# A change to a kernel

A Trainium2 kernel in raw Bass. Each change is traced through the code before it is run; then its result is given, and at the end why.

## The inputs

From the reference program:

~~~python
D_MODEL = 1024
BATCH = 1
SEQ = 512
DEPTH = 2
DEC_BATCH = 8
DEC_SEQ = 4
PAST_LEN = 4096
PAGE_SIZE = 128
N_MIXERS = 2
N_GLA = (DEPTH + 1) // 2
N_HGRN = DEPTH // 2
CHUNK = 64
GLA_HEADS = 4
GLA_KEY_DIM = D_MODEL // 2
GLA_VAL_DIM = D_MODEL
GLA_DK = GLA_KEY_DIM // GLA_HEADS
GLA_DV = GLA_VAL_DIM // GLA_HEADS
GLA_GATE_RANK = 16
GLA_GATE_NORM = 16.0
HGRN_EXPAND = 128
HGRN_HEADS = D_MODEL // HGRN_EXPAND
HGRN_F_DIM = D_MODEL
HGRN_I_DIM = D_MODEL
HGRN_DF = HGRN_F_DIM // HGRN_HEADS
HGRN_DI = HGRN_I_DIM // HGRN_HEADS
D_FF = 2816
PLE_DIM = 256
RMS_EPS = 1e-6
kernel_name = 'hybrid_gla_hgrn2_macaron_step'
_drawn_inputs = setup_inputs
def setup_inputs(seed: int = 0) -> dict:
    key = jax.random.key(seed)
    ks = iter(jax.random.split(key, 40))
    nrm = lambda shape, scale: jax.random.normal(next(ks), shape, jnp.float32) * scale
    gain = lambda shape: 1.0 + nrm(shape, 0.02)
    D = D_MODEL
    gla_in_w = 2 * GLA_KEY_DIM + 2 * GLA_VAL_DIM + GLA_GATE_RANK
    hgrn_in_w = 2 * HGRN_F_DIM + 2 * HGRN_I_DIM
    return {
        'x_prompt': nrm((BATCH, SEQ, D), 1.0),
        'x_sample': nrm((DEC_BATCH, DEC_SEQ, D), 1.0),
        'state_gla': nrm((N_GLA, DEC_BATCH, GLA_HEADS, GLA_DK, GLA_DV), 0.5),
        'state_hgrn': nrm((N_HGRN, DEC_BATCH, HGRN_HEADS, HGRN_DF, HGRN_DI), 0.5),
        'p_prompt': nrm((DEPTH, BATCH, SEQ, PLE_DIM), 1.0),
        'p_sample': nrm((DEPTH, DEC_BATCH, DEC_SEQ, PLE_DIM), 1.0),
        'ffn1_norm': gain((DEPTH, D)),
        'ffn1_w_gu': nrm((DEPTH, D, 2 * D_FF), D ** -0.5),
        'ffn1_w_down': nrm((DEPTH, D_FF, D), D_FF ** -0.5),
        'mix_norm': gain((DEPTH, D)),
        'gla_w_in': nrm((N_GLA, D, gla_in_w), D ** -0.5),
        'gla_w_gk_up': nrm((N_GLA, GLA_GATE_RANK, GLA_KEY_DIM), GLA_GATE_RANK ** -0.5),
        'gla_b_gk': nrm((N_GLA, GLA_KEY_DIM), 0.1),
        'gla_gn': gain((N_GLA, GLA_DV)),
        'gla_w_out': nrm((N_GLA, GLA_VAL_DIM, D), GLA_VAL_DIM ** -0.5),
        'hgrn_w_in': nrm((N_HGRN, D, hgrn_in_w), D ** -0.5),
        'hgrn_gn': gain((N_HGRN, HGRN_DI)),
        'hgrn_w_out': nrm((N_HGRN, HGRN_I_DIM, D), HGRN_I_DIM ** -0.5),
        'hgrn_lower_bounds': nrm((DEPTH, HGRN_F_DIM), 0.1),
        'ffn2_norm': gain((DEPTH, D)),
        'ffn2_w_gu': nrm((DEPTH, D, 2 * D_FF), D ** -0.5),
        'ffn2_w_down': nrm((DEPTH, D_FF, D), D_FF ** -0.5),
        'ple_norm': gain((DEPTH, D)),
        'ple_w_gate': nrm((DEPTH, D, D), D ** -0.5),
        'ple_w_proj': nrm((DEPTH, PLE_DIM, D), PLE_DIM ** -0.5),
        'final_norm': gain((D,)),
    }
def setup_inputs(seed=0):
    import zlib
    import numpy as np
    out = dict(_drawn_inputs(seed))
    spreads = {}
    factors = {'ffn1_norm': 3.729,
     'gla_gn': 15.034,
     'hgrn_gn': 57.296,
     'ffn2_norm': 6.566,
     'ple_norm': 64.0,
     'final_norm': 7.773}
    for name, (base, spread) in spreads.items():
        noise = np.random.default_rng([zlib.crc32(name.encode()), seed]).standard_normal(out[name].shape)
        drawn = base * np.exp(spread * noise) if base else spread * noise
        out[name] = __import__('jax').numpy.asarray(drawn.astype(out[name].dtype))
    for name, factor in factors.items():
        out[name] = (out[name] * factor).astype(out[name].dtype)
    return out
~~~

## The kernel

This version passes the check below. Parts that the changes do not touch are left out, as marked.

~~~python
from contextlib import ExitStack
import concourse.bass as bass
from concourse import mybir
ALU = mybir.AluOpType
ACT = mybir.ActivationFunctionType
F32 = mybir.dt.float32
F32R = mybir.dt.float32r
U32 = mybir.dt.uint32
P = 128
D = 1024
KT_D = D // P
T_PROMPT = 512
N_SEQ, T_SEQ = 8, 4
T_SAMPLE = N_SEQ * T_SEQ
T = T_PROMPT + T_SAMPLE
HALF = T // 2
# ... lines 17 to 41 left out
LASTTILE = T - P
# ... lines 43 to 79 left out
        self.feat0 = [0, 9, 17, 29][gi]
# ... lines 81 to 85 left out
        self.norm = 1 if self.gla else 5
# ... lines 87 to 107 left out
def build(nc, a, o):
    with ExitStack() as ctx:
        _build(nc, a, o, ctx)
def _build(nc, a, o, ctx):
    def sb(name, shape, dt=F32, where=ctx):
        return where.enter_context(nc.sbuf_tensor(name, shape, dt))
    ps = ctx.enter_context(nc.psum_tensor("ps", [P, 8, 512], F32))
    psf = ps[:].rearrange("p b n -> p (b n)")
    H = sb("h_resid", [P, KT_D, T])
    UH = sb("u_high", [P, KT_D, T], F32R)
    UL = sb("u_low", [P, KT_D, T], F32R)
    RAW = sb("w_raw", [P, RING, UNIT])
# ... lines 120 to 126 stand in the diff
    SEL = sb("sample_rows", [P, 2, T_SAMPLE])
    vecs = sb("vectors", [P, VROWS])
    lbd = sb("lbd", [P, 6, KT_D])
    consts = sb("consts", [P, 2])
# ... lines 131 to 136 stand in the diff
    DECS = sb("decay_seq", [P, 4, N_SEQ])
    with ExitStack() as region:
        HH = sb("hid_high", [P, NF, T], F32R, region)
        HL = sb("hid_low", [P, NF, T], F32R, region)
    with ExitStack() as region:
        sb("al6_free", [P, NF * T - 4 * 512 - 8 * KH * HALF], F32, region)
        SUM = sb("w_sums", [P, 4, 512], F32, region)
        TD = sb("u_diffs", [P, 4, 2, KH * HALF], F32R, region)
        HID = sb("hidden", [P, NF, T], F32, region)
    with ExitStack() as region:
        sb("al7_free", [P, NF * T - 8 * KH * HALF], F32, region)
        TDF = sb("u_diffs_full", [P, 4, 2, KH * HALF], F32, region)
    with ExitStack() as region:
        sb("al8_free", [P, 2 * NF * T - 5 * D], F32, region)
        XIN = sb("x_tok", [P, 5, D], F32, region)
    with ExitStack() as region:
        YF = sb("y_feat", [P, KT_D, T], F32, region)
        YT = sb("y_tok", [P, 5, D], F32, region)
    with ExitStack() as region:
# ... lines 156 to 161 left out
    with ExitStack() as region:
        OHB = sb("o_high_b", [P, 4, T], F32R, region)
    with ExitStack() as region:
# ... lines 165 to 175 left out
    with ExitStack() as region:
        for nm, w in (("al_q", 4 * T), ("al_k", 4 * T), ("al_g", 4 * T), ("al_v", 5 * VCOLS), ("al_at", 16 * P),
                      ("al_ats", 4 * T_SAMPLE), ("al_og", KT_D * T)):
            sb(nm, [P, w], F32, region)
# ... lines 180 to 183 left out
    with ExitStack() as region:
        for nm, w in (("al3_q", 4 * T), ("al3_k", 4 * T), ("al3_g", 4 * T), ("al3_v", 5 * VCOLS), ("al3_at", 16 * P),
                      ("al3_ats", 4 * T_SAMPLE)):
            sb(nm, [P, w], F32, region)
        OL = sb("o_low", [P, KT_D, T], F32R, region)
    with ExitStack() as region:
        sb("al2_q", [P, 4 * T], F32, region)
        ORS = sb("head_rstd", [P, 4, T], F32, region)
    with ExitStack() as region:
        for nm, w in (("al4_q", 4 * T), ("al4_k", 4 * T), ("al4_g", 4 * T), ("al4_v", 5 * VCOLS)):
            sb(nm, [P, w], F32, region)
        OHA = sb("o_high_a", [P, 4, T], F32R, region)
    with ExitStack() as region:
        for nm, w in (("al5_q", 4 * T), ("al5_k", 4 * T), ("al5_g", 4 * T), ("al5_v", 5 * VCOLS)):
            sb(nm, [P, w], F32, region)
# ... lines 199 to 202 left out
        return 2 * (e % 4) + e // 4 if e < 8 else 8
    gn = vecs[:, ROW_GN:ROW_GN + 3]
    bgk = vecs[:, ROW_BGK:ROW_BGK + 4]
# ... lines 206 to 212 stand in the diff
        "gd_ln k_made gate_made q_made kt_zero wup_zero k0_made diff_made ek_made eq_made kt_made qt_made lvl_mm lvl_out "
        "diag_mm diag_out sdiag_out slvl_out chunk_exp qin_made ksuf_made ksuf_exp kdec_made dec_made "
        "kd_turned kds_turned vec_turned vec_made kd_out u_mm s_made kmask_made us_mm snew_made o_mm os_mm "
# ... lines 216 to 221 left out
    def pair(b):
        return ps[:, b:b + 2, 0:HALF]
# ... lines 224 to 254 left out
    def sample_of(t, gr, h):
        t0 = gr.NH * T_PROMPT + h * T_SAMPLE
# ... lines 257 to 277 left out
    def p_sample_col(kt):
        return HALF + 32 + kt * T_SAMPLE
    T3, T2, T1, T4 = range(4)
    S3, S1, S2, S4 = range(4)
    P7 = ssq[:, 0:HALF]
# ... lines 283 to 293 left out
        return per * (NK * F + k) + i
    def prod_no(F, k, i):
# ... lines 296 to 302 stand in the diff
    block = ctx.enter_context(nc.Block())
    @block.sync
    def _(sp):
# ... lines 306 to 350 left out
        def store_states(gr):
# ... lines 352 to 354 left out
            sp.dma_start(out_p[0, 0, gr.h0:gr.h0 + gr.NH].rearrange("h k v -> k h v"),
                         ST[:, 3, :].rearrange("p (h v) -> p h v", h=gr.NH)).then_inc(s["out_state"], 16)
            for half in range(2):
                sp.wait_ge(s["snew_made"], N_SEQ * gr.gi + 4 * half + 4)
                for h in range(gr.NH):
                    sp.dma_start(out_s[0, 4 * half:4 * half + 4, gr.h0 + h].rearrange("b k v -> k b v"),
                                 S0[:, 4 * half:4 * half + 4, h * gr.V:(h + 1) * gr.V]).then_inc(s["out_state"], 16)
# ... lines 362 to 386 left out
        def ple(l):
            n = START["ple", l]
            for i, m in enumerate(PLE_ORDER):
# ... lines 390 to 394 left out
                if i == 3:
                    sp.wait_ge(s["h_done"], 8 * (4 * l + 3) + 8)
# ... lines 397 to 411 left out
        sp.wait_ge(s["out_state"], 16 * N_STATE[4])
    @block.tensor
    def _(pe):
# ... lines 415 to 419 left out
        def products(slot, nk, k0, kt_total, bank, xh, xl, m0=0, kw=P, before=None, w0=0, cut=HALF, read=None):
            for k in range(nk):
# ... lines 422 to 424 left out
                for part, (wk, x) in enumerate((("h", xh), ("h", xl), ("l", xh))):
                    for hf, (t0, t1) in enumerate(((0, cut), (cut, T))):
                        mm = pe.matmul(ps[:, bank + hf, 0:t1 - t0], weights(slot, w0 + k, wk, m0, P, kw),
                                       x[:, kk - w0, t0:t1],
# ... lines 429 to 432 left out
        def wait_u(e):
            def before(kk):
                pe.wait_ge(s["u_done"], 8 * e + kk + 1)
            return before
        def vectors():
            pe.wait_ge(s["const_dma"], 16 * (N_VEC_LOADS - 1))
            pe.wait_ge(s["h_done"], 8)
# ... lines 440 to 455 stand in the diff
            down = base + UP_UNITS
            def chunk(f):
                bank = 4 * f
                if f == 0 and e == 0:
                    pe.wait_ge(s["h_done"], 5)
                elif f == 0:
# ... lines 462 to 475 stand in the diff
                    if e == 0 and f == 1 and up == 0:
                        pe.wait_ge(s["vec_made"], 2)
            def block_of(x, kh, th):
                return lambda k: x[:, kh * KH + k, th * HALF:(th + 1) * HALF]
            def diff(t):
                return [lambda k, p=p: TD[:, t, p, k * HALF:(k + 1) * HALF] for p in range(2)]
            def product(h, xh, xl, bank, start):
                for k in range(KH):
                    for part, (w, x) in enumerate(((WH, xh), (WH, xl), (WL, xh))):
                        mm = pe.matmul(ps[:, bank, 0:HALF], half_slot(w, base, h)[:, k * P:(k + 1) * P], x(k),
# ... lines 486 to 523 left out
            def down_tile(i, m4, first):
                if first:
                    pe.wait_ge(s["prod_out"], nth(F, 4, NK - 2 if m4 < 2 else NK - 1, 4))
                else:
                    pe.wait_ge(s["h_done"], 8 * (e + 1) + m4 + 1)
                for u, (k0, k1) in enumerate(DOWN_KT):
# ... lines 530 to 541 left out
        def feature_tile(gr, j, n):
            e = gr.norm
            b = gr.feat_bank(j)
            if j < 2 and gr.g == 0:
# ... lines 546 to 553 stand in the diff
                if gr.g == 1:
                    pe.wait_ge(s["snew_made"], N_SEQ * gr.gi)
                    pe.wait_ge(s["var_ln"], 2 * gr.gi)
                else:
                    pe.wait_ge(s["feat_out"], gr.feat0 + 1)
            elif j == gr.nfeat + 1:
                pe.wait_ge(s["v_out"], 5 * gr.gi + 2)
            elif j == gr.nfeat + 2:
                pe.wait_ge(s["v_out"], 5 * gr.gi + 5)
# ... lines 563 to 568 stand in the diff
            elif gr.g == 1 and j == 1:
                pe.wait_ge(s["var_ln"], 2 * gr.gi - 1)
            unit_ready(n)
# ... lines 572 to 578 stand in the diff
            for j in range(gr.nfeat):
                feature_tile(gr, j, n)
                n += 1
# ... lines 582 to 598 left out
        def values(gr, u, n):
            unit_ready(n)
            for c in range(5):
                t0 = c * P if c < 4 else LASTTILE
                if u == 0 and c == 0:
                    pe.wait_ge(s["feat_out"], gr.feat0 + gr.nfeat + 1)
# ... lines 605 to 616 left out
        def diagonal(gr):
            gi = gr.gi
            pe.wait_ge(s["feat_out"], gr.feat0 + gr.nfeat)
# ... lines 620 to 662 left out
        def gk(gr, heads):
            for h in heads:
                if h == 0:
                    pe.wait_ge(s["w_gkup_in"], 16)
                pe.wait_ge(s["feat_out"], gr.feat0 + (1, 2, 4, 5)[h])
# ... lines 668 to 671 left out
        def mix(gr):
# ... lines 673 to 688 left out
            pe.wait_ge(s["feat_out"], gr.feat0 + gr.nfeat + 2)
# ... lines 690 to 703 left out
            pe.wait_ge(s["feat_out"], gr.feat0 + gr.nfeat + 4)
# ... lines 705 to 764 left out
        def out_proj(l):
# ... lines 766 to 788 left out
            for m in range(2, KT_D):
# ... lines 790 to 792 left out
                else:
                    pe.wait_ge(s["h_done"], 8 * e + {2: 1, 3: 2, 4: 3, 6: 4, 7: 4}[m])
# ... lines 795 to 803 left out
        def ple(l):
            n = START["ple", l]
            e = 4 * l + 3
            for i, m in enumerate(PLE_ORDER):
                unit_ready(n + i)
                if m is not None:
                    if m == 0:
                        pe.wait_ge(s["h_done"], 8 * e + 6)
                    elif 2 <= m < 6:
                        pe.wait_ge(s["p_out"], 8 * l + m + 3)
                    elif m >= 6:
                        pe.wait_ge(s["ple_t"], 8 * l + m - 3)
# ... lines 816 to 822 stand in the diff
                        for c in range(4):
                            turn_chunk(ps[:, 6 + kt, c * P:(c + 1) * P], PIN[:, c, kt * P:(kt + 1) * P], c)
# ... lines 825 to 830 stand in the diff
                            pe.wait_ge(s["p_lo"], 2 * l + 2)
                            pe.wait_ge(s["rstd_done"], e + 1)
# ... lines 833 to 838 left out
        def turn(src, m, bank):
            for c in range(4):
# ... lines 841 to 847 stand in the diff
        pe.wait_ge(s["x_in"], 16)
        for m in range(KT_D):
# ... lines 850 to 856 left out
            if m >= 4:
                pe.wait_ge(s["h_done"], m - 3)
            turn(XIN, m, 2 * (m % 4)).then_inc(s["x_turned"], 1)
# ... lines 860 to 879 left out
        pe.wait_ge(s["ssq_added"], 8 * 8 + 7)
        for i, sums in enumerate((ssq, tU)):
            if i:
                pe.wait_ge(s["sq_done"], 8 * 8 + 8)
            pe.wait_ge(s["ssq_turned"], i + 1)
            for c in range(5):
                cols = P if c < 4 else T_SAMPLE
                t0 = (2 * i + c // 2) * P
# ... lines 888 to 890 left out
        mm.then_inc(s["norm_mm"], 1)
        for c in range(3, 5):
            if c == 3:
                pe.wait_ge(s["ln_done"], N_LN)
# ... lines 895 to 900 left out
    def _(act):
        def high(n):
# ... lines 903 to 910 left out
            act.activation(WH[:, slot, :], RAW[:, slot, :], ACT.Copy).then_inc(s["hi_made"], 1)
        def square_out(e, m):
            act.wait_ge(s["h_done"], 8 * e + m + 1)
            act.wait_ge(s["ssq_added"], 8 * e + m - 1)
            act.activation((tG, tU)[m % 2][:, :], H[:, m, :], ACT.Square).then_inc(s["sq_done"], 1)
        def scaled_out(m):
            act.activation(YF[:, m, :], H[:, m, :], ACT.Copy, scale=gain_of(8, m)).then_inc(s["y_even"], 1)
            act.wait_ge(s["y_even"], m + 1)
            act.activation(odd_chunks(YF[:, m, :]), odd_chunks(H[:, m, :], -1), ACT.Copy, scale=gain_of(8, m))\
               .then_inc(s["y_made"], 1)
        def high_out(e, m):
            act.activation(UH[:, m, :], H[:, m, :], ACT.Copy, scale=gain_of(e, m)).then_inc(s["uh_done"], 1)
        def tile_out(e, m, mc):
            act.wait_ge(s["h_done"], m + (8 * e + 1))
            if not isinstance(m, int) or 8 * e + m >= 2:
                act.wait_ge(s["ssq_added"], m + (8 * e - 1))
            if not isinstance(m, int):
                act.wait_ge(s["pool_const"], 1)
            if e < 8:
                act.activation(flat_of(UH, m), flat_of(H, m), ACT.Copy,
                               scale=gain_of(e, m)).then_inc(s["uh_done"], 1)
            act.activation((tG, tU)[mc % 2][:, :], flat_of(H, m), ACT.Square).then_inc(s["sq_done"], 1)
        def gain_of(e, m):
            return gains[:, gain_row(e), m:m + 1] if isinstance(m, int) else \
# ... lines 935 to 943 stand in the diff
            if by_token:
                act.activation(rstdT[:, :], rstdT[:, :], ACT.Exp, scale=-0.5)
            act.activation(rstd[:, :], rstd[:, :], ACT.Exp, scale=-0.5).then_inc(s["rstd_done"], 1)
        def ffn(F):
# ... lines 948 to 957 left out
            def high_rows(k):
                g = wait_raw(k, 0)
                wait_free(k, "P2", 0)
                act.activation(half_slot(WH, base, 0, 2), RAW[:, g, :], ACT.Copy).then_inc(s["sum_hi"], 1)
            def high_sum2(k):
                wait_free(k, "P6", 2)
                act.wait_ge(s["sums_made"], nth(F, 3, k, 2))
                act.activation(half_slot(WH, base, 4), SUM[:, S2, :], ACT.Copy).then_inc(s["sum_hi"], 1)
            def high_sums(k):
                wait_free(k, "P5", 1)
                act.wait_ge(s["sums_made"], nth(F, 3, k, 1))
                act.activation(half_slot(WH, base, 2, 2), SUM[:, S3:S1 + 1, :].rearrange("p i n -> p (i n)"), ACT.Copy)\
                   .then_inc(s["sum_hi"], 1)
            def high_corner(k):
                u = wait_raw(k, 1)
                wait_free(k, "P4", 3)
                act.activation(half_slot(WH, base, 6), RAW[:, u, 512:1024], ACT.Copy).then_inc(s["sum_hi"], 1)
            def high_sum4(k):
                wait_free(k, "P3", 2)
                act.wait_ge(s["sums_made"], nth(F, 3, k, 3))
                act.activation(half_slot(WH, base, 5), SUM[:, S4, :], ACT.Copy).then_inc(s["sum_hi"], 1)
            def part_copy(k, i):
# ... lines 980 to 983 left out
                act.activation(ps[:, b + 1, 0:HALF], ps[:, b, 0:HALF], ACT.Copy).then_inc(s["part_copied"], 1)
            def part7(k):
# ... lines 986 to 988 left out
                act.activation(P7, ps[:, 4 * (k % 2) + 3, 0:HALF], ACT.Copy).then_inc(s["part_copied"], 1)
            def up_out(f):
# ... lines 991 to 993 left out
                act.wait_ge(s["pool_const"], 1)
                act.activation(halves(tU[:, :]), pair(4 * f + 2), ACT.Copy, scale=-1.0).then_inc(s["up_evicted"], 1)
            def silu(f):
# ... lines 997 to 1000 left out
                act.activation(tG[:, :], tG[:, :], ACT.Silu).then_inc(s["silu_done"], 1)
            def hid_high(f):
# ... lines 1003 to 1007 left out
                act.activation(HH[:, f, :], HID[:, f, :], ACT.Copy).then_inc(s["hid_hi"], 1)
            high(base + 2)
            high(base + 3)
            for i in range(KH):
                act.wait_ge(s["h_done"], 8 * e + i + 1)
                act.activation(SUM[:, i, 0:HALF], H[:, i, 0:HALF], ACT.Copy, scale=gain_of(e, i)).then_inc(s["b11_made"], 1)
# ... lines 1014 to 1019 left out
            for i, (t, sign) in enumerate(((T1, -1.0), (T2, -1.0), (T3, 1.0), (T4, -1.0))):
                act.wait_ge(s["diff_u"], 16 * F + 4 * i + 4)
                act.activation(TD[:, t, 0, :], TDF[:, t, 1, :], ACT.Copy, scale=sign).then_inc(s["diff_hi"], 1)
# ... lines 1023 to 1107 left out
        def queries(gr, h0, h1):
            act.wait_ge(s["feat_out"], gr.feat0 + 4 + h1)
# ... lines 1110 to 1113 left out
        def values_out(gr, tiles):
            act.wait_ge(s["mm_units"], gr.v_unit + 4)
            act.wait_ge(s["rstd_done"], gr.norm + 1)
# ... lines 1117 to 1124 left out
        def level_queries(gr, l):
# ... lines 1126 to 1130 left out
            elif gi:
                act.wait_ge(s["out_state"], 16 * N_STATE[gi])
# ... lines 1133 to 1172 left out
        def gate_end(gr):
# ... lines 1174 to 1182 left out
            act.activation(ex, ex, ACT.Ln, bias=consts[:, 1:2]).then_inc(s["gd_ln"], 1)
            act.wait_ge(s["kx_made"], k)
            act.activation(kk, kk, ACT.Exp).then_inc(s["k_made"], 1)
        def log_sigmoid_tail(gr, x):
# ... lines 1187 to 1193 left out
            act.activation(ex, ex, ACT.Ln, bias=consts[:, 1:2]).then_inc(s["gate_ln"], 1)
        def mix(gr):
# ... lines 1196 to 1213 left out
            act.wait_ge(s["feat_out"], gr.feat0 + gr.nfeat + 4)
# ... lines 1215 to 1217 left out
            act.activation(SQ, ps[:, 2:4, :], ACT.Copy).then_inc(s["sq_out"], 1)
# ... lines 1219 to 1230 left out
            if gr.g == 1:
                act.wait_ge(s["og_made"], 2 * gi)
                act.wait_ge(s["og_made_p"], 2 * gi)
                for j in (0, 2):
                    act.activation(OHA[:, j:j + 2, :], OG[:, j:j + 2, :], ACT.Copy).then_inc(s["out_hi"], 1)
# ... lines 1236 to 1239 left out
            act.activation(ORS[:, 0:NH, T_PROMPT:T], ps[:, 1, P:P + NH * T_SAMPLE].rearrange("p (h t) -> p h t", h=NH),
                           ACT.Ln, bias=consts[:, 0:1], scale=1.0 / gr.V).then_inc(s["var_ln"], 1)
# ... lines 1242 to 1244 left out
        def out_high(l):
            for j in range(4):
# ... lines 1247 to 1249 left out
                act.activation(OHB[:, j, :], OG[:, 4 + j, :], ACT.Copy).then_inc(s["out_hi"], 1)
# ... lines 1251 to 1256 left out
        def ple(l):
# ... lines 1258 to 1262 left out
            for i, m in enumerate(PLE_ORDER):
# ... lines 1264 to 1266 left out
                if m == 0:
                    norm(e)
                    for kt in range(2):
                        act.wait_ge(s["p_feat"], 2 * (2 * l + kt + 1))
                        act.activation(PH[:, kt, :], PT[:, kt, :], ACT.Copy).then_inc(s["p_hi"], 1)
# ... lines 1272 to 1287 left out
            if l == 0:
                next_high((KT_D - 2,))
                act.wait_ge(s["mm_units"], n + len(PLE_ORDER))
                act.wait_ge(s["h_done"], 8 * (e + 1) + KT_D)
# ... lines 1292 to 1305 left out
        act.wait_ge(s["pool_const"], 1)
        def x_out(m):
            act.wait_ge(s["x_turned"], m + 1)
            act.wait_ge(s["h_done"], m)
            act.activation(H[:, m, :], psf[:, 1024 * (m % 4):1024 * (m % 4) + T], ACT.Copy).then_inc(s["h_done"], 1)
        def square(c):
            rows = P if c < 4 else T_SAMPLE
            x = XIN[0:rows, c, :]
            act.activation(x, x, ACT.Square, accum_out=rstdT[0:rows, c:c + 1]).then_inc(s["sq_done"], 4 if c == 4 else 1)
        def square_sums(c):
            rows = P if c < 4 else T_SAMPLE
            turn = mirror if c % 2 else ident
            act.activation(tG[0:rows, c * P:c * P + rows], turn[0:rows, 0:rows], ACT.Copy, scale=rstdT[0:rows, c:c + 1])\
               .then_inc(s["ssq_added"], 4 if c == 4 else 1)
        for m in range(KT_D):
# ... lines 1321 to 1324 left out
            act.wait_ge(s["h_done"], m + 1)
# ... lines 1326 to 1328 left out
        def token_sums():
# ... lines 1330 to 1332 left out
            act.wait_ge(s["sq_done"], 8)
            for c in range(5):
                square_sums(c)
        def lower_bounds():
# ... lines 1337 to 1341 left out
            act.activation(lbd[:, 5, :], lbd[:, 2, :], ACT.Ln, bias=consts[:, 1:2]).then_inc(s["lb_c"], 1)
# ... lines 1343 to 1353 left out
        act.wait_ge(s["norm_mm"], 9)
        act.activation(rstdT[:, 0:4], ps[:, 6, 0:4], ACT.Ln, bias=consts[:, 0:1], scale=1.0 / D).then_inc(s["ln_done"], 1)
        act.activation(rstdT[0:T_SAMPLE, 4:5], ps[0:T_SAMPLE, 6, 4:5], ACT.Ln, bias=consts[0:T_SAMPLE, 0:1], scale=1.0 / D)\
           .then_inc(s["ln_done"], 1)
        act.wait_ge(s["ln_done"], N_LN)
        act.activation(rstdT[:, 0:4], rstdT[:, 0:4], ACT.Exp, scale=-0.5).then_inc(s["rstd_done"], 1)
        act.activation(rstdT[0:T_SAMPLE, 4:5], rstdT[0:T_SAMPLE, 4:5], ACT.Exp, scale=-0.5).then_inc(s["rstd_done"], 1)
        act.wait_ge(s["rstd_done"], 10)
        for c in (1, 3):
            act.wait_ge(s["y_turned"], c + 1)
            act.activation(YT[:, c, :], psf[:, 1024 * c:1024 * c + D], ACT.Copy, scale=rstdT[:, c:c + 1]).then_inc(s["y_out_a"], 1)
    @block.vector
    def _(dve):
        def low(n):
            slot = n % RING
            dve.wait_ge(s["hi_made"], n + 1)
            dve.tensor_tensor(WL[:, slot, :], RAW[:, slot, :], WH[:, slot, :].bitcast(F32), ALU.subtract)\
               .then_inc(s["lo_made"], 1)
# ... lines 1372 to 1377 stand in the diff
            dve.wait_ge(s["uh_done"], m + (8 * e + 1))
            sc = gains[:, gain_row(e), m:m + 1] if isinstance(m, int) else gains[:, gain_row(e), bass.ds(m, 1)]
            dve.scalar_tensor_tensor(out=flat_of(UL, m), in0=flat_of(H, m), scalar=sc,
                                     in1=flat_of(UH, m).bitcast(F32), op0=ALU.mult, op1=ALU.subtract)\
               .then_inc(s["u_done"], 1)
        def ffn(F):
            base, e = START["ffn", F], 2 * F
            t1, t2 = slice(0, HALF), slice(HALF, T)
            def gate_out(f):
# ... lines 1387 to 1389 left out
                dve.wait_ge(s["rstd_done"], e + 1)
                dve.tensor_tensor(halves(tG[:, :]), pair(4 * f), halves(rstd[:, :]), ALU.mult).then_inc(s["tg_done"], 1)
            def diffs():
                def td(t, i):
                    return TDF[:, t, 1, i * HALF:(i + 1) * HALF]
                for i in range(KH):
# ... lines 1396 to 1401 stand in the diff
                                             in1=td(T1, i), op0=ALU.mult, op1=ALU.subtract).then_inc(s["diff_u"], 1)
                for i in range(KH):
                    dve.wait_ge(s["diff_u"], 16 * F + 4 + i + 1)
                    dve.tensor_tensor(td(T3, i), td(T2, i), SUM[:, i, 0:HALF], ALU.subtract).then_inc(s["diff_u"], 1)
                for i in range(KH):
                    dve.scalar_tensor_tensor(out=td(T4, i), in0=H[:, KH + i, t1], scalar=gains[:, gain_row(e), KH + i:KH + i + 1],
                                             in1=td(T2, i), op0=ALU.mult, op1=ALU.subtract).then_inc(s["diff_u"], 1)
            def diff_low(i, t, sign):
                dve.wait_ge(s["diff_u"], 16 * F + 16)
                dve.wait_ge(s["diff_hi"], 4 * F + i + 1)
                dve.scalar_tensor_tensor(out=TD[:, t, 1, :], in0=TDF[:, t, 1, :], scalar=sign,
                                         in1=TD[:, t, 0, :].bitcast(F32), op0=ALU.mult, op1=ALU.subtract)\
                   .then_inc(s["diff_lo"], 1)
            def sums(k):
# ... lines 1416 to 1447 left out
            def out11(k):
                dve.wait_ge(s["hid_mul"], NF * F + PLAIN + k)
                dve.wait_ge(s["prod_mm"], prod_no(F, k, "P2"))
                dve.tensor_tensor(tG[:, t1], ps[:, 4 * (k % 2), 0:HALF], rstd[:, t1], ALU.mult).then_inc(s["prod_out"], 1)
            def out22(k):
# ... lines 1453 to 1455 left out
                dve.tensor_tensor(tU[:, t2], ps[:, b + 1, 0:HALF], P7, ALU.add).then_inc(s["prod_out"], 1)
            def out21(k):
                b = 4 * (k % 2)
                dve.wait_ge(s["prod_mm"], prod_no(F, k, "P4"))
                dve.tensor_tensor(tU[:, t1], ps[:, b + 2, 0:HALF], P7, ALU.add).then_inc(s["prod_out"], 1)
            def out12(k):
                dve.wait_ge(s["prod_mm"], prod_no(F, k, "P3"))
                dve.tensor_tensor(tG[:, t2], ps[:, 4 * (k % 2) + 1, 0:HALF], rstd[:, t2], ALU.mult).then_inc(s["prod_out"], 1)
            def last_hidden():
# ... lines 1465 to 1467 left out
                dve.tensor_tensor(HID[:, NF - 1, :], tG[:, :], tU[:, :], ALU.mult).then_inc(s["hid_mul"], 1)
            def hid_low(f):
                dve.wait_ge(s["hid_hi"], NF * F + f + 1)
                dve.tensor_tensor(HL[:, f, :], HID[:, f, :], HH[:, f, :].bitcast(F32), ALU.subtract).then_inc(s["hid_done"], 1)
# ... lines 1472 to 1528 left out
            for m in range(KT_D):
# ... lines 1530 to 1537 left out
                dve.tensor_tensor(tile_of(H, m), pair(b), tile_of(H, m), ALU.add).then_inc(s["h_done"], 1)
                tile_low(e + 1, m)
        def feature_out(gr, j, n, dst, scale=None):
            dve.wait_ge(s["mm_units"], n + 1)
            dve.wait_ge(s["rstd_done"], gr.norm + 1)
            src = pair(gr.feat_bank(j))
            if scale is None:
                dve.tensor_tensor(halves(dst), src, halves(rstd[:, :]), ALU.mult).then_inc(s["feat_out"], 1)
            else:
                dve.scalar_tensor_tensor(out=halves(dst), in0=src, scalar=scale, in1=halves(rstd[:, :]),
                                         op0=ALU.mult, op1=ALU.mult).then_inc(s["feat_out"], 1)
        def head_out(gr, j, n, t, h, scale):
            dve.wait_ge(s["mm_units"], n + 1)
            dve.wait_ge(s["rstd_done"], gr.norm + 1)
# ... lines 1552 to 1558 left out
            ins.then_inc(s["feat_out"], 1)
# ... lines 1560 to 1567 left out
        def features(gr):
# ... lines 1569 to 1577 left out
            for j, (dst, h, scale) in enumerate(dests):
# ... lines 1579 to 1585 left out
                    n += 1
                    continue
# ... lines 1588 to 1593 stand in the diff
                    dve.wait_ge(s["og_made"], 2 * gr.gi)
                    dve.wait_ge(s["og_made_p"], 2 * gr.gi)
# ... lines 1596 to 1728 left out
        def gate_key(gr):
            dve.wait_ge(s["c_made"], gr.gi - 1)
            dve.tensor_tensor(K[:, :], G[:, :], K[:, :], ALU.subtract).then_inc(s["kx_made"], 1)
# ... lines 1732 to 1746 left out
        def mix(gr):
# ... lines 1748 to 1752 left out
            dve.tensor_tensor(view(EX, 0, [(2 * P, 2 * NH), (P, 2), (1, P)]), view(G, P - 1, [(2 * P, 2 * NH), (1, 2), (0, P)]),
                              view(G, 0, [(2 * P, 2 * NH), (P, 2), (1, P)]), ALU.subtract).then_inc(s["ksuf_made"], 1)
# ... lines 1755 to 1823 left out
        def out_low(l, i, k0, k1):
            dve.wait_ge(s["out_hi"], 6 * l + i + 1)
            hi = OHA[:, k0:k1, :] if k0 < 4 else OHB[:, k0 - 4:k1 - 4, :]
            dve.tensor_tensor(OL[:, k0:k1, :], OG[:, k0:k1, :], hi.bitcast(F32), ALU.subtract).then_inc(s["out_lo"], 1)
        def out_proj(l):
# ... lines 1829 to 1832 left out
            for m in range(KT_D):
# ... lines 1834 to 1837 left out
                dve.tensor_tensor(tile_of(H, m), pair(OUT_BANKS[m]), tile_of(H, m), ALU.add).then_inc(s["h_done"], 1)
# ... lines 1839 to 1841 left out
        def ple(l):
            e, n = 4 * l + 3, START["ple", l]
            def residual(m):
# ... lines 1845 to 1847 left out
                dve.tensor_tensor(H[:, m, :], H[:, m, :], GT[:, m, :], ALU.add).then_inc(s["h_done"], 1)
            for i, m in enumerate(PLE_ORDER):
                last = l == 0 and m == KT_D - 1
# ... lines 1851 to 1856 stand in the diff
                        dve.tensor_copy(PT[:, kt, T_PROMPT:T], ps[:, 1, p_sample_col(kt):p_sample_col(kt) + T_SAMPLE])\
                           .then_inc(s["p_feat"], 1)
                if m is not None:
# ... lines 1860 to 1869 left out
                    dve.wait_ge(s["rstd_done"], e + 1)
                    dve.tensor_tensor(halves(GT[:, m, :]), pair(2 * (m % 4)), halves(rstd[:, :]), ALU.mult).then_inc(s["ple_t"], 1)
                    if m == 0:
                        for kt in range(2):
                            dve.wait_ge(s["p_hi"], 2 * l + kt + 1)
                            dve.tensor_tensor(PL[:, kt, :], PT[:, kt, :], PH[:, kt, :].bitcast(F32), ALU.subtract).then_inc(s["p_lo"], 1)
# ... lines 1876 to 1885 left out
            residual(KT_D - 1)
            for m in range(KT_D - 2, KT_D):
# ... lines 1888 to 1894 stand in the diff
                dve.wait_ge(s["h_done"], m)
            dve.tensor_copy(H[:, m, :], psf[:, 1024 * (m % 4):1024 * (m % 4) + T]).then_inc(s["h_done"], 1)
# ... lines 1897 to 1899 left out
        for m in range(KT_D):
            if m % 2 and m + 1 < KT_D:
                x_out(m + 1)
            dve.wait_ge(s["h_done"], m + 1)
# ... lines 1904 to 1909 left out
        dve.tensor_tensor(lbd[:, 0, :], lbr[:, 0, :], lbr[:, 1, :], ALU.subtract).then_inc(s["lb_a"], 1)
# ... lines 1911 to 1916 left out
        def bounds():
            dve.wait_ge(s["lb_a"], 2)
            dve.wait_ge(s["lb_c"], 1)
            dve.scalar_tensor_tensor(out=LLB, in0=lbd[:, 4, :], scalar=0.0, in1=lbd[:, 5, :], op0=ALU.min, op1=ALU.subtract)\
               .then_inc(s["lb_done"], 1)
            dve.scalar_tensor_tensor(out=L1M, in0=lbd[:, 0, :], scalar=0.0, in1=lbd[:, 5, :], op0=ALU.min, op1=ALU.subtract)\
# ... lines 1923 to 1934 left out
        dve.wait_ge(s["ssq_added"], 8 * 8 + 7)
        dve.tensor_copy(rstd[:, 0:2 * P].rearrange("p (a t) -> p a t", a=2), odd_chunks(ssq[:, :], -1)).then_inc(s["ssq_turned"], 1)
        dve.wait_ge(s["sq_done"], 8 * 8 + 8)
        dve.tensor_copy(rstd[:, 2 * P:4 * P].rearrange("p (a t) -> p a t", a=2), odd_chunks(tU[:, :], -1)).then_inc(s["ssq_turned"], 1)
        dve.wait_ge(s["rstd_done"], 10)
# ... lines 1940 to 1945 left out
    def _(pool):
        def square_in(e, m, mc, first):
            pool.wait_ge(s["sq_done"], m + (8 * e + 1))
            if first:
                pool.tensor_copy(ssq[:, :], (tG, tU)[mc % 2][:, :]).then_inc(s["ssq_added"], 1)
            else:
                pool.wait_ge(s["ssq_added"], m + 8 * e)
                pool.tensor_tensor(ssq[:, :], ssq[:, :], (tG, tU)[mc % 2][:, :], ALU.add).then_inc(s["ssq_added"], 1)
# ... lines 1954 to 1956 left out
        def ffn(F):
            for f in range(NF - 1):
# ... lines 1959 to 1963 left out
                pool.tensor_tensor(HID[:, f, :], tG[:, :], tU[:, :], ALU.mult).then_inc(s["hid_mul"], 1)
            squares(2 * F + 1)
        def mix(gr):
            gi, NH = gr.gi, gr.NH
            if gr.g == 0:
                pool.wait_ge(s["h_done"], 8 * gr.norm + 8)
            if gr.has_r:
                pool.memset(WUP, 0.0).then_inc(s["wup_zero"], 1)
# ... lines 1972 to 1978 stand in the diff
            for l in range(LEVELS):
                n, L = LEVELS * gi + l, 1 << l
# ... lines 1981 to 1983 left out
                if l == 0:
                    pool.wait_ge(s["feat_out"], gr.feat0 + gr.nfeat)
# ... lines 1986 to 2004 left out
        pool.memset(tG[:, 4 * P:T], 0.0).then_inc(s["tail_zero"], 1)
        pool.memset(consts[:, 0:1], EPS).then_inc(s["pc"], 1)
        pool.memset(consts[:, 1:2], 1.0).then_inc(s["pool_const"], 1)
        pool.wait_ge(s["pc"], 6)
        pool.affine_select(out=ident[:, :], in_=ident[:, :], compare_op=ALU.not_equal, fill=1.0, base=0,
                           pattern=[[-1, P]], channel_multiplier=1).then_inc(s["ident_made"], 1)
        pool.affine_select(out=mirror[:, :], in_=mirror[:, :], compare_op=ALU.not_equal, fill=1.0, base=1 - P,
                           pattern=[[1, P]], channel_multiplier=1).then_inc(s["ident_made"], 1)
# ... lines 2013 to 2033 left out
        for l in range(2):
# ... lines 2035 to 2038 left out
            pool.wait_ge(s["out_state"], 16 * N_STATE[2 * l + 2])
# ... lines 2040 to 2063 left out
~~~

## The check

Each version is built for the chip and then run in the instruction-level simulator with its race detector on. The run must end, and the outputs must be finite and agree with the reference within bounds. A version can fail by a data race, a semaphore race, a deadlock, NaN or inf, wrong values, a read of memory that it has not written, or a refusal by the build. The simulator fills memory that was never written with NaN and refuses most reads of bytes that still belong to an earlier tile.

## Change 1, to the kernel above

~~~diff
--- before.py
+++ after.py
@@ -120,7 +120,10 @@
     WH = sb("w_high", [P, RING, UNIT], F32R)
     WL = sb("w_low", [P, RING, UNIT], F32R)
     ident = sb("ident", [P, P])
-    ones = sb("ones", [P, P])
+    with ExitStack() as region:
+        ones_set = sb("ones_set", [P, P], F32, region)
+    ONES = sb("ones", [P, P], F32R)
+    ones = ONES[:, :].bitcast(F32)
     mirror = sb("mirror", [P, P])
     masks = sb("masks", [P, LEVELS, 2, 64])
     seqmask = sb("seqmask", [P, 2, REP])
@@ -131,6 +134,8 @@
     rstd = sb("rstd", [P, T])
     rstdT = sb("rstd_tok", [P, 5])
     ssq = sb("ssq", [P, T])
+    with ExitStack() as region:
+        SSQ_PARTS = [sb(nm, [P, T], F32R, region) for nm in ("ssq_high", "ssq_low")]
     tG = sb("t_gate", [P, T])
     tU = sb("t_up", [P, T])
     DEC = sb("decay_chunk", [P, 4, NCH])
@@ -206,7 +211,7 @@
     lbr = vecs[:, ROW_LB:VROWS].rearrange("p (l m) -> p l m", m=KT_D)
     names = (
         "raw0 raw1 raw2 raw3 hi_made lo_made mm_units pc masks_made tail_zero const_dma norm_in x_in x_in0 x_in1 x_in2 x_in3 w_gkup_in p_in s0_in out_y "
-        "out_state dve_const pool_const ident_made x_turned h_done uh_done sq_done u_done ssq_added norm_mm "
+        "out_state dve_const pool_const ident_made x_turned h_done uh_done sq_done u_done ssq_added ssq_hi ssq_lo norm_mm "
         "b11_made diff_u diff_hi diff_lo sums_made sum_hi sum_lo prod_mm part_copied prod_out down_scaled "
         "ln_done rstd_done tg_done up_evicted silu_done hid_mul hid_hi hid_done feat_out v_out lb_a lb_b lb_c "
         "lb_done gk_mm x_out x_made gate_abs gate_exp gate_ln ls_made c_made kx_made gd_made gd_abs gd_exp "
@@ -296,7 +301,7 @@
         n = 7 * k + {"P1": 0, "P6": 2, "P2": 3, "P7": 4, "P5": 5, "P4": 6, "P3": 8}[i]
         return 7 * NK * F + min(max(n, 1), 7 * NK)
     def norm_bank(e):
-        return 4 if e else 2
+        return (2, 4, 6, 4, 6, 6, 6, 4)[e]
     SAMPLE_PART = 3
     def part_no(j):
         return j + 1 if j < 2 else j + 2
@@ -440,16 +445,22 @@
             pe.transpose(ps[:, 7, 0:VROWS], ROWS, ident[0:VROWS, 0:VROWS]).then_inc(s["vec_turned"], 1)
         def norm(e, by_token=False):
             pe.wait_ge(s["ssq_added"], 8 * e + 8)
-            pe.wait_ge(s["h_done"], 8 * e + 7)
             if e == 0:
+                pe.wait_ge(s["h_done"], 7)
                 pe.wait_ge(s["up_evicted"], 1)
-            sums = ssq if e else tG
-            for hf in range(2):
-                mm = pe.matmul(ps[:, norm_bank(e) + hf, 0:HALF], ones[:, :], sums[:, hf * HALF:(hf + 1) * HALF], start=True, stop=True)
+                for hf in range(2):
+                    mm = pe.matmul(ps[:, norm_bank(e) + hf, 0:HALF], ones[:, :], tG[:, hf * HALF:(hf + 1) * HALF], start=True, stop=True)
+            else:
+                pe.wait_ge(s["h_done"], 8 * e + 8)
+                pe.wait_ge(s["ssq_lo"], e)
+                for i, x in enumerate(SSQ_PARTS):
+                    for hf in range(2):
+                        mm = pe.matmul(ps[:, norm_bank(e) + hf, 0:HALF], ONES[:, :], x[:, hf * HALF:(hf + 1) * HALF],
+                                       start=(i == 0), stop=(i == 1))
             if by_token:
                 for c in range(5):
                     t0 = c * P if c < 4 else LASTTILE
-                    mm = pe.matmul(ps[:, 4, 300 + c:301 + c], ssq[:, t0:t0 + P], ones[:, 0:1], start=True, stop=True)
+                    mm = pe.matmul(ps[:, norm_bank(e), 300 + c:301 + c], ssq[:, t0:t0 + P], ones[:, 0:1], start=True, stop=True)
             mm.then_inc(s["norm_mm"], 1)
         def ffn(F):
             base, e = START["ffn", F], 2 * F
@@ -462,14 +473,14 @@
                     pe.wait_ge(s["h_done"], 8 * e + 6)
                 else:
                     pe.wait_ge(s["h_done"], 8 * e + 8)
-                    if e:
-                        pe.wait_ge(s["rstd_done"], e + 1)
                 for up in range(2):
                     n = base + 2 * f + up
+                    if f and up and e:
+                        pe.wait_ge(s["rstd_done"], e + 1)
                     unit_ready(n)
                     products(n % RING, KT_D, 0, KT_D, bank + 2 * up, UH, UL,
                              before=wait_u(e) if f == 0 else None).then_inc(s["mm_units"], 1)
-                    if up == 0 and f == (0 if e else 1):
+                    if (f, up) == ((0, 1) if e else (1, 0)):
                         norm(e)
                     if e == 0 and f == 0 and up == 0:
                         vectors()
@@ -546,8 +557,6 @@
                 pe.wait_ge(s["h_done"], 8 * e + 6)
             elif gr.g == 0 and j == 2:
                 pe.wait_ge(s["h_done"], 8 * e + 8)
-                pe.wait_ge(s["rstd_done"], e + 1)
-                pe.wait_ge(s["feat_out"], gr.feat0 + j - 1)
             elif j == gr.nfeat:
                 if gr.has_r:
                     pe.wait_ge(s["x_out"], 1)
@@ -563,6 +572,8 @@
             elif j == gr.nfeat + 3:
                 pe.wait_ge(s["feat_out"], gr.feat0 + j)
             elif 2 <= j < gr.nfeat:
+                if j == 3:
+                    pe.wait_ge(s["rstd_done"], e + 1)
                 pe.wait_ge(s["feat_out"], gr.feat0 + j - 1)
             elif gr.g == 1 and j == 0:
                 pe.wait_ge(s["sq_out"], gr.gi)
@@ -572,7 +583,7 @@
             products(n % RING, KT_D, 0, KT_D, b, UH, UL,
                      before=wait_u(e) if j == 0 and gr.g == 0 else None,
                      cut=T_PROMPT // 2 if gr.has_r <= j < gr.nfeat else HALF).then_inc(s["mm_units"], 1)
-            if j == 0 and gr.g == 0:
+            if j == 1 and gr.g == 0:
                 norm(e, True)
         def features(gr):
             n = gr.start
@@ -816,7 +827,6 @@
                     products((n + i) % RING, KT_D, 0, KT_D, 2 * (m % 4), UH, UL, before=wait_u(e) if m == 0 else None,
                              read=s["u_free"] if l == 0 and m == KT_D - 1 else None).then_inc(s["mm_units"], 1)
                 if m == 0:
-                    norm(e)
                     pe.wait_ge(s["p_in"], 32 * (l + 1))
                     pe.wait_ge(s["h_done"], 8 * e + 8)
                     for kt in range(2):
@@ -825,6 +835,7 @@
                         mm = pe.transpose(ps[:, 1, p_sample_col(kt):p_sample_col(kt) + T_SAMPLE],
                                           PIN[0:T_SAMPLE, 4, kt * P:(kt + 1) * P], ident[0:T_SAMPLE, 0:T_SAMPLE])
                     mm.then_inc(s["p_turned"], 1)
+                    norm(e)
                 if m is None:
                     for j in range(4 * (i - 2), 4 * (i - 2) + 4):
                         if j == 0:
@@ -841,7 +852,7 @@
                 turn_chunk(psf[:, bank * 512 + c * P:bank * 512 + (c + 1) * P], src[:, c, m * P:(m + 1) * P], c)
             return pe.transpose(psf[:, bank * 512 + 4 * P:bank * 512 + 4 * P + T_SAMPLE],
                                 src[0:T_SAMPLE, 4, m * P:(m + 1) * P], ident[0:T_SAMPLE, 0:T_SAMPLE])
-        pe.wait_ge(s["dve_const"], 1)
+        pe.wait_ge(s["dve_const"], 2)
         for i in range(20):
             pe.matmul(ps[:, 5, 0:P], ones[:, :], ones[:, :], start=True, stop=True)
         pe.wait_ge(s["ident_made"], 2)
@@ -935,9 +946,12 @@
                 gains[:, gain_row(e), bass.ds(m, 1)]
         def norm(e, by_token=False):
             act.preload_act_table_set("natural_log_exp_and_others")
+            if e:
+                act.wait_ge(s["ssq_added"], 8 * e + 8)
+                act.activation(SSQ_PARTS[0][:, :], ssq[:, :], ACT.Copy).then_inc(s["ssq_hi"], 1)
             act.wait_ge(s["norm_mm"], e + 1)
             if by_token:
-                act.activation(rstdT[:, :], ps[:, 4, 300:305], ACT.Ln, bias=consts[:, 0:1], scale=1.0 / D).then_inc(s["ln_done"], 1)
+                act.activation(rstdT[:, :], ps[:, norm_bank(e), 300:305], ACT.Ln, bias=consts[:, 0:1], scale=1.0 / D).then_inc(s["ln_done"], 1)
             act.activation(halves(rstd[:, :]), pair(norm_bank(e)), ACT.Ln, bias=consts[:, 0:1], scale=1.0 / D).then_inc(s["ln_done"], 1)
             done = e + 1 + (e > 0) + (e > 4)
             act.wait_ge(s["ln_done"], done)
@@ -1372,6 +1386,9 @@
         def ahead(n):
             if n + 2 < N_UNITS:
                 low(n + 2)
+        def ssq_low(e):
+            dve.wait_ge(s["ssq_hi"], e)
+            dve.tensor_tensor(SSQ_PARTS[1][:, :], ssq[:, :], SSQ_PARTS[0][:, :].bitcast(F32), ALU.subtract).then_inc(s["ssq_lo"], 1)
         def tile_low(e, m):
             if e == 8:
                 return
@@ -1396,6 +1413,8 @@
                     dve.wait_ge(s["b11_made"], 4 * F + i + 1)
                     dve.scalar_tensor_tensor(out=td(T1, i), in0=H[:, i, t2], scalar=gains[:, gain_row(e), i:i + 1],
                                              in1=SUM[:, i, 0:HALF], op0=ALU.mult, op1=ALU.subtract).then_inc(s["diff_u"], 1)
+                if e:
+                    ssq_low(e)
                 for i in range(KH):
                     dve.wait_ge(s["diff_u"], 16 * F + i + 1)
                     dve.scalar_tensor_tensor(out=td(T2, i), in0=H[:, KH + i, t2], scalar=gains[:, gain_row(e), KH + i:KH + i + 1],
@@ -1588,6 +1607,8 @@
                 if not gr.gla and j == 7:
                     gate_end(gr)
                 ahead(n)
+                if gr.g == 0 and j == 0:
+                    ssq_low(gr.norm)
                 if gr.gi == 1 and j == 1:
                     log_sigmoid(gr)
                 if gr.g == 1 and j == 0:
@@ -1851,6 +1872,7 @@
                 if not last:
                     ahead(n + i)
                 if m == 0:
+                    ssq_low(e)
                     dve.wait_ge(s["p_turned"], l + 1)
                     for kt in range(2):
                         dve.tensor_copy(PT[:, kt, 0:T_PROMPT], ps[:, 6 + kt, :]).then_inc(s["p_feat"], 1)
@@ -1888,7 +1910,9 @@
                 tile_low(e + 1, m)
             if l == 0:
                 ahead(n + len(PLE_ORDER) - 1)
-        dve.memset(ones[:, :], 1.0).then_inc(s["dve_const"], 1)
+        dve.memset(ones_set[:, :], 1.0).then_inc(s["dve_const"], 1)
+        dve.wait_ge(s["dve_const"], 1)
+        dve.tensor_copy(ONES[:, :], ones_set[:, :]).then_inc(s["dve_const"], 1)
         def x_out(m):
             dve.wait_ge(s["x_turned"], m + 1)
             if m:
@@ -1972,7 +1996,7 @@
                 pool.wait_ge(s["wup_zero"], 1)
                 pool.dma_start(KTb[P - 16:P, 1, 0:512], a["gla_w_gk_up"][0]).then_inc(s["w_gkup_in"], 16)
             if gr.g == 0:
-                pool.wait_ge(s["ssq_added"], 8 * gr.norm + 8)
+                pool.wait_ge(s["norm_mm"], gr.norm + 1)
             else:
                 pool.wait_ge(s["lvl_mm"], LEVELS * gi)
             pool.memset(tU[:, 0:P], 0.0).then_inc(s["kt_zero"], 1)
~~~

### Trace

1. The hunks, in order.
   - Allocation: `ones_set` in a closed region, then `ONES` (F32R) with `ones` as its F32 view.
   - Allocation: `SSQ_PARTS` (`ssq_high`, `ssq_low`, F32R `[P, T]`) in a region closed just before `tG`, `tU`.
   - Names: `ssq_hi`, `ssq_lo` added.
   - `norm_bank`: `(2,4,6,4,6,6,6,4)[e]`.
   - PE `norm`: for e>0 two F32R passes over the parts, new waits; token columns go to `norm_bank(e)`.
   - PE ffn: norm moves from after (f,up)=(0,0) to after (0,1); the `rstd_done` wait moves to f=1, up=1.
   - PE `feature_tile`: norm moves from after j=0 to after j=1; j=2 loses `rstd_done` and `feat_out`; j=3 gains `rstd_done`.
   - PE `ple`: norm goes after the transposes of p.
   - PE start: `dve_const` 2.
   - ACT `norm`: Copy of `ssq` into the high part, `ssq_hi`.
   - DVE `ssq_low`, called in `diffs`, `features`, `ple`; the ones memset becomes memset plus copy.
   - Pool: the `tU` memset waits for `norm_mm`.

2. Ones. The DVE issues `dve.memset(ones_set...)`, waits for `dve_const` 1, then copies to `ONES`. The closed region puts both at one address, so the copy is exactly in place, not shifted. The Trainium skill page on VectorE warns that a same-engine read after write needs a semaphore; that wait is present. PE waits for 2 before any use of `ones`. 1.0 survives the F32R write, so this closes.

3. Aliases of the parts. After the region closes, `tG` takes the place of `ssq_high` and `tU` that of `ssq_low`, equal sizes, so no space is added. Squares alternate `(tG, tU)[m % 2]`: m=6 in `tG`, m=7 in `tU`. Can ACT overwrite `tG` while the pool still reads a square? ACT waits for `ssq_added` 8e+8, and the pool increments that only after each read. For e=1 that is 16. `tU` is written by the DVE after `ssq_hi`, which follows the same count. Both are safe.

4. Semaphore counts. Norms run in order e=0 (ffn0), 1 (mix), 2 (ffn1), 3 (ple), 4, 5, 6, 7. `ssq_hi` and `ssq_lo` skip e=0, so each has value e after norm e. The calls are `if e: ssq_low(e)` in `diffs` for 2, 4, 6; `gr.g == 0 and j == 0` for 1 and 5; `m == 0` in `ple` for 3 and 7. There is one writer engine per semaphore, so first trip 1, middle trip 4 and last trip 7 all match.

5. Next readers and writers of `ssq`. Token matmuls, ACT and DVE read it. The pool's next `tensor_copy(ssq...)` waits for a square of stage e+1, which ACT issues after waiting for `norm_mm` in `norm(e)`. PE had waited for `ssq_lo`, so all three readers are finished by then. `P7` sits in `ssq[:, 0:HALF]` and is written by ACT later than its norm in the same way.

6. PE `norm` arithmetic. Pass i=0 starts banks b and b+1, pass i=1 adds to each. The starts clear bits in different banks, so no open sum is lost. High plus low restores `ssq`. ACT Copy and DVE subtract both write F32R tensors, and 272 columns fit a bank. The token columns start groups in bank b at 300 to 304, past 272 and after both passes of b are finished. The clear touches bits, not data. Values agree.

7. Ffn banks, e=2, 4, 6. f=0 uses banks 0 to 3, the norm 6 and 7, f=1 banks 4, 5 and then 6, 7. f=1 up=1 waits for `rstd_done` e+1, which follows ACT's read. Are banks 6, 7 still held by the residual of the stage before? `pe.wait_ge(s["h_done"], 8 * e + 8)` precedes the norm. Does f=0 up=1 (banks 2, 3) now run too early, having lost the 8e+7 wait? up=0 waits for `u_done` 8e+8 at its last k, and `u_done` follows `uh_done`, which follows `h_done`. Closed.

8. Ffn progress. ACT issues `high(base + 2)`, `high(base + 3)` and the b11 copies first. DVE T1 needs only b11, then `ssq_low` needs `ssq_hi`. PE needs units base and base+1, lowered by the `ahead` of the stage before. Whether ACT's norm lies in lines 1014 to 1019, ahead of the `diff_u` waits for T2, is not printed; nor is the place of `gate_out(0)` and `up_out(0)` among their neighbours. If norm did come there first, the cycle is open: T1, high part, low part, PE, rstd. `gate_out`'s write of `tG` waits for `rstd_done`, so it comes after PE's reads. No printed line closes a cycle.

9. Mix banks. The norm follows j=1, in bank 4 for e=1 and 6 for e=5; `norm` waits for `h_done` 8e+8, so older readers are gone. j=2 no longer waits for feature 0's eviction. Does its bank equal that of j=0 or the norm's? `feat_bank` is in left-out lines. j=3 waits for `rstd_done` and `feat_out` 2, which guards the norm bank from there on. The tile j=nfeat of the group without r needs only `feat_out` feat0+1, which suggests feature 0's bank is not recycled by every second tile. The differing entries 4 and 6 also fit a bank map taken per group. No conflict is shown, and none is excluded.

10. Mix progress. PE: j=0, j=1, norm. DVE: `ahead(n)`, then `ssq_low`, then the feature write. The `og_made` waits that guard destinations come after this point, so the eviction, which waits for `rstd_done`, stands after `ssq_low` as far as the lines show. `ahead(start)` needs `hi_made` start+3, so ACT must make unit start+2 before its norm; that order is not printed. Unit start+1 was lowered earlier.

11. Pool in mix. `tU[:, 0:P]` zeroing would spoil the low part that PE reads. The wait is now `norm_mm` gr.norm+1, which comes after the last matmul of the norm. It also implies the old `ssq_added` count. Closed.

12. Ple. Order on PE: m=0 product (banks 0, 1), p transposes (banks 6, 7 and the tail of bank 1), `p_turned`, norm in 4 and 5. DVE calls `ssq_low` before it waits for `p_turned`, and the transposes wait for no rstd, so no cycle arises there. `ahead(n)` before it has the same hidden dependence as step 10. The projections wait for `rstd_done` e+1 before j=0, and m=2 for `p_out`, so bank 4 is read first.

13. e=0 keeps `tG`, bank 2, `h_done` 7 and its place after (1,0). `rstd_done` still rises once per norm and the `ln_done` formula is unaltered, so the waits further on hold.

14. Weighing. The riskiest access is the parts overlying `tG` and `tU`; `ssq_added` 8e+8 on one side and `norm_mm` on the other close it, with the pool memset moved to match. The remaining doubt is `feat_bank(2)` and the ACT order in left-out lines. The printed lines give no fault, so a pass is the forecast.

Verdict before the run: it passes the check (chance of passing: 73 in 100).

### Result

The version passed the check. It also gave the right result on a Trainium2 chip.

## Why change 1 passed

A near version read memory that it had not written, or went out of bounds:

~~~text
RuntimeError: Attempt to read data for sbuf tensor ones (id: 14) accessed memory that's potentially conflicting with
  - ones_r (line 113, 
~~~

From that version to this one:

~~~diff
--- before.py
+++ after.py
@@ -122,6 +122,7 @@
     ident = sb("ident", [P, P])
     with ExitStack() as region:
-        ONES = sb("ones_r", [P, P], F32R, region)
-    ones = sb("ones", [P, P])
+        ones_set = sb("ones_set", [P, P], F32, region)
+    ONES = sb("ones", [P, P], F32R)
+    ones = ONES[:, :].bitcast(F32)
     mirror = sb("mirror", [P, P])
     masks = sb("masks", [P, LEVELS, 2, 64])
@@ -1910,7 +1911,7 @@
             if l == 0:
                 ahead(n + len(PLE_ORDER) - 1)
-        dve.memset(ones[:, :], 1.0).then_inc(s["dve_const"], 1)
+        dve.memset(ones_set[:, :], 1.0).then_inc(s["dve_const"], 1)
         dve.wait_ge(s["dve_const"], 1)
-        dve.tensor_copy(ONES[:, :], ones[:, :]).then_inc(s["dve_const"], 1)
+        dve.tensor_copy(ONES[:, :], ones_set[:, :]).then_inc(s["dve_const"], 1)
         def x_out(m):
             dve.wait_ge(s["x_turned"], m + 1)
~~~

The weakest place is the constant of ones, which has two storage names at one address. The new code writes it in the order `dve.memset(ones_set[:, :], 1.0)`, `dve.wait_ge(s["dve_const"], 1)`, `dve.tensor_copy(ONES[:, :], ones_set[:, :])`. After the copy the bytes belong to `ones`, the last tensor written, and `ones_set` is never read again. `ones = ONES[:, :].bitcast(F32)` is a view of that same tensor, so the F32 matmuls and the F32R matmuls both read under the owner's name. `pe.wait_ge(s["dve_const"], 2)` keeps PE off until the copy is done.

The near version allocated `ones_r` in the closed region and a separate tensor `ones` over it. It set `ones`, then copied into `ones_r`, so the copy took the bytes away from `ones`, while reads such as `ones[:, :]` still named `ones`. The message gives that pair: a read of "sbuf tensor ones" conflicting with "ones_r". Which read stopped first is not shown; likely PE's first matmul on `ones`.

The deciding rule comes from the check: the simulator "refuses most reads of bytes that still belong to an earlier tile". It goes by tensor, though both tensors would hold 1.0. What the near version would do on a chip is not run.

The trace in hindsight. The forecast was right. Step 2 decided the real risk only in part: it found the shared address, the semaphore and the value 1.0, but closed without asking under which tensor's name `ones` is read after the copy.

Step 9 is too broad at "the group without r needs only `feat_out` feat0+1", which holds only where g is 0: that wait is the `else` of `if gr.g == 1`, so a group with g equal to 1 waits for `snew_made` and `var_ln` instead, with or without r.

Steps 8, 9 and 10 rested on left-out lines (ACT's order, `feat_bank`), and their claims of units lowered earlier were guesses. The pass settles that the simulated run met no deadlock or bank conflict there. Step 14 ranked the `tG` and `tU` overlay as riskiest; the near version's run points to `ones`.

To carry over. When a constant is given a second dtype by overlaying two tensors and copying in place, check that every later read goes through the tensor written last, or a bitcast of it, since the checker tracks the owner and not the value.
